# A change to a kernel

A Trainium2 kernel in Tile. Each change is traced through the code before it is run; then its result is given, and at the end why.

## The inputs

From the reference program:

~~~python
D_MODEL = 1024
BATCH = 1
SEQ = 256
DEPTH = 2
GRID_W = 64
CTX_LEN = 256
N_MIXERS = 2
N_POOL_GROUPS = 4
POOL_WINDOWS = (2, 4, 8, 16)
POOL_GROUP_DIM = D_MODEL // N_POOL_GROUPS
HEAD_DIM = 128
N_Q_HEADS = D_MODEL // HEAD_DIM
N_KV_HEADS = 2
Q_PER_KV = N_Q_HEADS // N_KV_HEADS
QKV_DIM = (N_Q_HEADS + 2 * N_KV_HEADS) * HEAD_DIM
ROPE_THETA = 10000.0
Q_BLOCK = 128
D_FF = 4 * D_MODEL
N_MOD = 6
EPS = 1e-6
N_POOL_LAYERS = (DEPTH + 1) // 2
N_ATTN_LAYERS = DEPTH // 2
DEPTH_2 = 4
N_MIXERS_2 = 3
HEAD_DIM_2 = 64
PLE_DIM = 256
D_FF_2 = 4 * D_MODEL
NORM_EPS = 1e-6
NEG_INF = -1e30
REL_BUCKETS = 32
REL_MAX_DIST = 128
REL_HEADS = D_MODEL // HEAD_DIM_2
DA_HEADS = D_MODEL // (2 * HEAD_DIM_2)
DA_IN = 3 * D_MODEL
NSA_HEADS = D_MODEL // HEAD_DIM_2
NSA_KV_GROUPS = 4
NSA_GROUP_SIZE = NSA_HEADS // NSA_KV_GROUPS
NSA_CMP_LEN = 32
NSA_CMP_STRIDE = 16
NSA_CMP_HIDDEN = 256
NSA_SEL_LEN = 64
NSA_TOP_N = 16
NSA_WINDOW = 512
NSA_Q_CHUNK = 64
NSA_FORCE_SCORE = 1e4
def setup_inputs(seed=0):
    out = dict(first_inputs(seed))
    for name, value in second_inputs(seed + 1).items():
        if name != "x":
            out[name + "_2"] = value
    return out
def setup_inputs(seed=0):
    import zlib
    import numpy as np
    out = dict(_drawn_inputs(seed))
    spreads = {}
    factors = {'g_q': 8.0, 'g_k': 8.0, 'da_subln_2': 3.255}
    for name, (base, spread) in spreads.items():
        noise = np.random.default_rng([zlib.crc32(name.encode()), seed]).standard_normal(out[name].shape)
        drawn = base * np.exp(spread * noise) if base else spread * noise
        out[name] = __import__('jax').numpy.asarray(drawn.astype(out[name].dtype))
    for name, factor in factors.items():
        out[name] = (out[name] * factor).astype(out[name].dtype)
    return out
~~~

## The kernel

This version passes the check below. Parts that the changes do not touch are left out, as marked.

~~~python
import math
from contextlib import ExitStack
import numpy as np
import concourse.bass as bass
import concourse.tile as tile
from concourse import mybir
from concourse._compat import with_exitstack
F32 = mybir.dt.float32
F32R = mybir.dt.float32r
BF16 = mybir.dt.bfloat16
AF = mybir.ActivationFunctionType
OP = mybir.AluOpType
AX = mybir.AxisListType
PSUM = bass.MemoryType.PSUM
P = 128
D = 1024
T = 256
EPS = 1e-6
NEG = -1e30
RAW_BUFS = 4
W_BUFS = 8
LEAD = 4
class Unit:
    def __init__(self, hi, lo, stream, index):
        self.hi, self.lo, self.stream, self.index = hi, lo, stream, index
    def done(self):
        self.stream.done_units.add(self.index)
class Stream:
# ... lines 29 to 39 left out
        self.raw = {}
        self.ready = {}
        self.open_units = {}
    def add(self, src, units, split=True):
        if not isinstance(src, tuple):
            src = (tuple(src.shape[1:]), [(lambda v: v, src)])
        b = len(self.blocks)
        self.blocks.append(src)
        self.open_units[b] = len(units)
        for u in units:
            self.units.append((b, u, split))
    def add_rows(self, w, r0, n, c0=0, c1=D):
        for r in range(0, n, 2):
            m = min(2, n - r)
            src = w[r0 + r * P:r0 + (r + m) * P, c0:c1].rearrange("(k p) f -> p k f", p=P)
            self.add(src, [(slice(j, j + 1), slice(0, c1 - c0)) for j in range(m)])
    def add_cols(self, w, c0, c1, step):
        for b0 in range(c0, c1, 2 * step):
            b1 = min(b0 + 2 * step, c1)
            src = w[:, b0:b1].rearrange("(k p) f -> p k f", p=P)
            n = src.shape[1]
            self.add(src, [(slice(0, n), slice(f, min(f + step, b1 - b0))) for f in range(0, b1 - b0, step)])
    def add_cols_inter(self, w, starts, n):
        for b0 in range(0, n, 2 * P):
            at = len(self.units)
            for c0 in starts:
                self.add_cols(w, c0 + b0, c0 + b0 + 2 * P, P)
            got = self.units[at:]
            self.units[at:] = [got[b * 2 + f] for f in range(2) for b in range(len(starts))]
    def add_pairs(self, w, c0, c1, kstep):
        n = w.shape[0] // P
        for k0 in range(0, n, 2 * kstep):
            src = w[k0 * P:(k0 + 2 * kstep) * P, c0:c1].rearrange("(k p) f -> p k f", p=P)
            self.add(src, [(slice(j, j + kstep), slice(0, c1 - c0)) for j in (0, kstep)])
    def add_whole(self, src):
        self.add(src, [None], split=False)
    def ndone(self):
        while self.done_front < len(self.split_ids) and self.split_ids[self.done_front] in self.done_units:
            self.done_front += 1
        return self.done_front
    def pump_loads(self):
        while self.loaded < len(self.blocks):
            b = self.loaded
            free = [i for i, o in enumerate(self.spare_of) if o is None or self.open_units[o] == 0]
            if len(self.raw_ids) < RAW_BUFS or self.open_units[self.raw_ids[-RAW_BUFS]] == 0:
                t = self.k.base.tile([P, 2048], F32, tag="raw", bufs=RAW_BUFS, name=f"raw{b}")
                self.raw_ids.append(b)
            elif free and b < 20:
                t = self.spare[free[0]]
                self.spare_of[free[0]] = b
# ... lines 90 to 97 left out
    def finish_half(self):
        if self.half:
            i, b, v, h3, l3, h4, l4 = self.half
            self.half = None
            self.nc.vector.tensor_sub(l4, v, h4.bitcast(F32))
            self.ready[i] = Unit(h3, l3, self, i)
            self.open_units[b] -= 1
            self.pump_loads()
    def split_one(self):
# ... lines 107 to 114 left out
        self.pump_loads()
        if b not in self.raw:
            return False
        v = self.raw[b]
        if split:
# ... lines 120 to 122 left out
            hi = self.k.base.tile([P, 1024], F32R, tag="wh", bufs=W_BUFS, name=f"wh{i}")
            lo = self.k.base.tile([P, 1024], F32R, tag="wl", bufs=W_BUFS, name=f"wl{i}")
# ... lines 125 to 138 left out
    def get(self):
        i = self.cur
        while self.split <= i:
            assert self.split_one(), (i, self.split, self.done_front)
        if i not in self.ready:
            self.finish_half()
        self.cur += 1
        return self.ready.pop(i)
    def close_whole(self):
        i = self.cur - 1
        self.open_units[self.units[i][0]] -= 1
        self.done_units.add(i)
        self.pump_loads()
class K:
    pass
def bcast_row(ap1d, n):
    return bass.AP(tensor=ap1d.tensor, offset=ap1d.offset, ap=[[0, P], [1, n]])
@with_exitstack
def tile_net(ctx: ExitStack, tc: tile.TileContext, A, out, last="all"):
# ... lines 158 to 162 left out
    base = k.base = ctx.enter_context(tc.tile_pool(name="base", bufs=1))
    psum = ctx.enter_context(tc.tile_pool(name="psum", bufs=1, space=PSUM))
    ws = Stream(k)
    uid = [0]
    def nm(s):
        uid[0] += 1
        return f"{s}_{uid[0]}"
# ... lines 170 to 172 left out
        def __init__(self, gen):
            self.gen, self.wait, self.live = gen, 0, True
        def step(self, w=1.0):
            self.wait -= w
            if self.wait > 0:
                return
            try:
                self.wait = next(self.gen) or 1
            except StopIteration:
                self.live = False
    def start(gen):
        t = Task(gen)
        t.step()
        if t.live:
            bg.append(t)
        return t
    def finish(*tasks):
        for t in tasks:
            while t.live:
                t.wait = 0
                t.step()
            if t in bg:
                bg.remove(t)
    def after(*tasks):
        while any(t.live for t in tasks):
            yield 1
    part = [0.0]
    def tick(w=1.0):
        for t in list(bg):
            t.step(w)
            if not t.live:
                bg.remove(t)
        part[0] += w
        if part[0] < 1:
            return
        part[0] = 0.0
        if hold[0]:
            hold[0] -= 1
        else:
            ws.split_one()
    def bank(tag, shape=(P, 512)):
        bufs = {"acc": 4, "up": 2, "tp": 2}[tag]
        return psum.tile(list(shape), F32, tag=tag, bufs=bufs, name=nm(tag))
    def small(pool, cols, tag, bufs):
        return pool.tile([P, cols], F32, tag=tag, bufs=bufs, name=nm(tag))
    def mm3(ps, lh, ll, rh, rl, st, sp_):
        pe.matmul(ps, lh, rh, start=st, stop=False)
        pe.matmul(ps, lh, rl, start=False, stop=False)
        pe.matmul(ps, ll, rh, start=False, stop=sp_)
    cst = base.tile([P, A["consts"].shape[1]], F32, name="cst")
# ... lines 223 to 228 left out
    ones = base.tile([P, P], F32, name="ones")
    vec.memset(ones, 1.0)
    mhalf = base.tile([P, 64], F32, name="mhalf")
    pool_e.memset(mhalf, -0.5)
    junk = base.tile([P, 1024], BF16, name="junk")
    def sumsq(dst, src):
        n = src.shape[-1]
        act.activation(junk[:, :n], src, AF.Square, scale=1.0 / 32, accum_out=dst)
    def rpow(dst, src):
        pool_e.tensor_tensor(out=dst, in0=src, in1=mhalf[:, :src.shape[-1]], op=OP.pow)
    X = [base.tile([P, D], F32, name=f"x{t}") for t in range(2)]
    wqkv, wo = A["w_qkv"][0], A["w_o"][0]
    def plan_ada(i, blocks, rs=(0, 1)):
        for b in blocks:
            for r in rs:
                ws.add_whole(A["w_ada"][i][r * 512:(r + 1) * 512, b * 512:(b + 1) * 512].rearrange("(k p) f -> p k f", p=P))
    def plan_mlp(w1, w2, after=None, first=True):
        for fb in range(8):
            if fb:
                ws.add_cols(w1, fb * 512, fb * 512 + 512, P)
            elif first:
                ws.add_pairs(w1, 0, 512, 2)
            if after:
                after(fb, 0)
            ws.add_rows(w2, fb * 512, 4)
            if after:
                after(fb, 1)
    def plan_sq(w):
        ws.add_rows(w, 0, 4)
        ws.add_rows(w, 512, 4)
# ... lines 259 to 275 left out
    def plan_nsa_out(w):
        for c in range(2):
            for r in (0, 2):
                parts = [(lambda v, g=g: v[g * 64:(g + 1) * 64],
                          w[(8 * c + 4 * g + r) * 64:(8 * c + 4 * g + r + 2) * 64, :].rearrange("(r d) f -> d r f", d=64))
                         for g in range(2)]
                ws.add(((2, 1024), parts), [(slice(q, q + 1), slice(0, 1024)) for q in range(2)])
    between = {1: (0, 10), 2: (0, 11), 3: (1, 0), 4: (1, 1), 5: (1, 2), 6: (1, 3)}
    def ada_between(fb, r):
        if fb in between:
            i, b = between[fb]
            plan_ada(i, (b,), (r,))
# ... lines 288 to 320 left out
    main = ctx.enter_context(tc.tile_pool(name="main", bufs=1))
    def w2():
        return main.tile([P, 512], F32, tag="w2", bufs=6, name=nm("w2"))
    def u2(dt=F32):
        return main.tile([P, 512], dt, tag="u", bufs=6, name=nm("u"))
    def xT():
        t = main.tile([P, 2, 8, T], F32R, tag="xT", bufs=2, name=nm("xT"))
        return t[:, 0], t[:, 1]
    TOK = [slice(t * P, (t + 1) * P) for t in range(2)]
    HF = [slice(h * 512, (h + 1) * 512) for h in range(2)]
    def rows_phase(n, lhs, on_tile, lead=LEAD, before=None):
        hi, lo = lhs
        acc, us = {}, []
        def do(t, i):
            if i == 0:
                acc[t] = [bank("acc"), bank("acc")]
            if before:
                before(t, i)
            u = us[i]
            for hf in range(2):
                mm3(acc[t][hf], hi[:, i, TOK[t]], lo[:, i, TOK[t]], u.hi[:, 0, HF[hf]], u.lo[:, 0, HF[hf]], i == 0, i == n - 1)
# ... lines 342 to 362 left out
    def post(*args):
        for _ in post_gen(*args):
            pass
# ... lines 366 to 383 left out
                pe.transpose(ps[:, j, :], X[t][:, (hf * 4 + j) * P:(hf * 4 + j + 1) * P], ident)
            hold[0] += 1
            if g8 is None:
                sl = slice(hf * 4, hf * 4 + 4)
                act.activation(hi[:, sl, TOK[t]], ps, AF.Copy)
                vec.tensor_sub(lo[:, sl, TOK[t]], ps, hi[:, sl, TOK[t]].bitcast(F32))
            else:
                for j in range(4):
                    c = hf * 4 + j
                    act.activation(hi[:, c, TOK[t]], ps[:, j, :], AF.Copy, scale=g8[:, c:c + 1])
                for j in range(4):
                    c = hf * 4 + j
                    vec.scalar_tensor_tensor(lo[:, c, TOK[t]], ps[:, j, :], g8[:, c:c + 1], hi[:, c, TOK[t]].bitcast(F32),
                                             op0=OP.mult, op1=OP.subtract)
            if hf == 0:
                yield 1
    def mlp(xt, ready, on_tile, extra=None, us0=None):
        hi, lo = xt
        acc, tasks = {}, [None, None]
        for fb in range(8):
            U = []
            if fb == 0:
                us = us0 or [ws.get() for _ in range(4)]
                U = [(u2(F32R), u2(F32R)) for _ in range(2)]
                sqs = []
                if us0:
                    hold[0] += 4
                def sq_T(t):
                    tp = bank("tp", (P, 4, P))
                    for f in range(4):
                        pe.transpose(tp[:, f, :], sqs[t][:, f * P:(f + 1) * P], ident)
                    for p2 in range(2):
                        src = tp[:, 2 * p2:2 * p2 + 2, :]
                        h, l = (x.rearrange("p (f t) -> p f t", f=2)[:, :, TOK[t]] for x in U[p2])
                        act.activation(h, src, AF.Copy)
                        vec.tensor_sub(l, src, h.bitcast(F32))
                for t in range(2):
                    finish(ready[t])
                    ps = bank("up")
                    for n in range(4):
                        for j in range(2):
                            c = 2 * n + j
                            mm3(ps, hi[:, c, TOK[t]], lo[:, c, TOK[t]], us[n].hi[:, j, :], us[n].lo[:, j, :], c == 0, c == 7)
                        if t:
                            us[n].done()
                        if t and n == 2:
                            sq_T(0)
                        tick()
                    r, q = w2(), w2()
                    act.activation(r, ps, AF.Relu)
                    vec.scalar_tensor_tensor(q, ps, 0.0, r, op0=OP.max, op1=OP.mult)
                    sqs.append(q)
            else:
                for f in range(4):
                    u = ws.get()
                    if f % 2 == 0:
                        bk = bank("up")
                    for c in range(8):
                        mm3(bk[:, (f % 2) * T:(f % 2 + 1) * T], u.hi[:, c, :], u.lo[:, c, :], hi[:, c, :], lo[:, c, :], c == 0, c == 7)
                        if c == 3:
                            tick()
                    u.done()
                    if f % 2:
                        U.append(usplit(bk))
                    tick()
            if extra:
                extra(fb, 0)
            def down(t, f, u):
                uh, ul = U[f // 2]
                o = (f % 2) * T + t * P
                if t not in acc:
                    acc[t] = [bank("acc"), bank("acc")]
                for hf in range(2):
                    mm3(acc[t][hf], uh[:, o:o + P], ul[:, o:o + P], u.hi[:, 0, HF[hf]], u.lo[:, 0, HF[hf]],
                        fb == 0 and f == 0, fb == 7 and f == 3)
            if fb == 0:
                us = [ws.get() for _ in range(4)]
                for t in range(2):
                    for f in range(4):
                        if f == 2 and not t:
                            sq_T(1)
                        down(t, f, us[f])
                        if t:
                            us[f].done()
                        tick()
            elif fb < 7:
                for f in range(4):
                    u = ws.get()
                    down(0, f, u)
                    tick()
                    down(1, f, u)
                    u.done()
                    tick()
            else:
                us = [ws.get() for _ in range(4)]
                for t in range(2):
                    for f in range(4):
                        down(t, f, us[f])
                        if t:
                            us[f].done()
                        if f == 3:
                            hold[0] += 1
                        tick()
                    tasks[t] = start(on_tile(t, acc[t]))
            if extra:
                extra(fb, 1)
        return tasks
    def usplit(ps):
        r, q = w2(), w2()
        h, l = u2(F32R), u2(F32R)
        act.activation(r, ps, AF.Relu)
        vec.scalar_tensor_tensor(q, ps, 0.0, r, op0=OP.max, op1=OP.mult)
        act.activation(h, q, AF.Copy)
        vec.tensor_sub(l, q, h.bitcast(F32))
        return h, l
    adas, blk1 = ExitStack(), ExitStack()
    adap = adas.enter_context(tc.tile_pool(name="adap", bufs=1, side="right"))
    gtp = blk1.enter_context(tc.tile_pool(name="gtp", bufs=1, side="right"))
    def gain_half(ap1d, hf):
        t = adap.tile([P, 512], F32, tag="gh", bufs=2, name=nm("gh"))
        sp.dma_start(t, bcast_row(ap1d[hf * 512:(hf + 1) * 512], 512))
        return t
    cc = adap.tile([16, 3, P], F32, name="cc")
    for s in range(2):
        sp.dma_start(cc[8 * s:8 * s + 8, 0, :], (A["c"][0] if s == 0 else A["c_ctx"]).rearrange("(k p) -> k p", p=P))
    C = [gtp.tile([P, D], F32, tag="c", bufs=2, name=f"c{t}") for t in range(2)]
    ws.paused = True
    wtag = [0]
    def wtile():
        wtag[0] += 1
        return base.tile([P, 1024], F32R, tag=("wl", "wh")[wtag[0] % 2], bufs=W_BUFS, name=nm("wt")).bitcast(F32)
    pm = [wtile()[:, :544] for _ in range(2)]
    spare = main.tile([P, 2, 2048], F32R, tag="xT", bufs=2, name="spare").bitcast(F32)
    ws.spare = [spare[:, i] for i in range(2)]
    ws.spare_of = [None, None]
    for t in range(2):
        sp.dma_start(X[t], A["x"][0, t * P:(t + 1) * P, :])
    for j in range(2):
        sp.dma_start(pm[j], A["poolm"][:, j * 544:(j + 1) * 544])
    for t in range(2):
        sp.dma_start(C[t], A["ctx"][0, t * P:(t + 1) * P, :])
    g32 = u2()[:32, :P]
    sp.dma_start(g32[0:16, :], A["g_mix_pre"].rearrange("l (c p) -> (l c) p", p=P))
    sp.dma_start(g32[16:32, :], A["g_mlp_pre"].rearrange("l (c p) -> (l c) p", p=P))
    ws.pump_loads()
    bts = [adap.tile([12, 512], F32, tag="bt", bufs=1, name="bt0")]
    act.dma_start(bts[0], A["b_ada"][0].rearrange("(b f) -> b f", f=512))
    emat = adap.tile([12, 56], F32, name="emat")
    act.dma_start(emat, A["emat"])
    sil = adap.tile([P, 8, 32], F32, name="sil")
    cols = adap.tile([P, 4, 8, 2], F32, name="cols")
    cols0 = adap.tile([P, 2, 8, 2], F32, name="cols0")
    gT1 = adap.tile([P, 32], F32, name="gT1")
    gT2 = base.tile([P, 4, 4, 8], F32, name="gT2")
    epsc = base.tile([P, 1], F32, name="epsc")
    vec.memset(epsc, EPS)
    pool_e.memset(sil, 0.0)
    XC = X + C
    act.activation(cc[:, 1], cc[:, 0], AF.Tanh, scale=0.5)
# ... lines 543 to 546 left out
    def ada(i, b, use, tag="tp", pace=False):
        ps = bank(tag)
        raw = ws.get()
# ... lines 550 to 557 left out
        raw = ws.get()
# ... lines 559 to 562 left out
        act.activation(m4, ps, AF.Copy)
        if pace is not None:
            yield 1
        use(m4, b % 2)
    def as_rows(put, sels=(0, 1), tag="tp"):
        def use(m4, half):
            for s in sels:
                ps = bank(tag)
                pe.matmul(ps, (selx, selc)[s], m4, start=True, stop=True)
                put(s, half, ps)
        return use
    def as_cols(n, g8=None, tag="tp", cols=cols):
        def use(m4, half):
            ps = bank(tag, (P, 4, 2))
            for j in range(4):
                pe.matmul(ps[:, j, :], m4[:, j * P:(j + 1) * P], sel2, start=True, stop=True)
            dst = cols[:, n, half * 4:half * 4 + 4, :]
            if g8 is None:
                vec.tensor_copy(dst, ps)
            else:
                vec.scalar_tensor_tensor(dst, ps, 1.0, g8[:, half * 4:half * 4 + 4].unsqueeze(2).to_broadcast([P, 4, 2]),
                                         op0=OP.add, op1=OP.mult)
        return use
    def stats(xt):
        m = small(base, 1, "st_m", 4)
        v = small(base, 1, "st_v", 4)
        r = small(base, 1, "st_r", 8)
        sumsq(m, xt)
        vec.tensor_scalar(v, m, EPS, None, op0=OP.add)
        rpow(r, v)
        return r
# ... lines 594 to 599 left out
        def turned(hf):
            ps = bank(early or "tp", (P, 4, P))
            for j in range(4):
                pe.matmul(ps[:, j, :], xt[:, (hf * 4 + j) * P:(hf * 4 + j + 1) * P], dg, start=True, stop=True)
            return ps
# ... lines 605 to 630 left out
    dram = ctx.enter_context(tc.tile_pool(name="dram", bufs=1, space=bass.MemoryType.DRAM))
    biasd = dram.tile([16, P, T], F32, name="biasd")
    bcd = dram.tile([P, 512], F32, name="bcd")
    rb = u2()[:16, :384]
    peT = base.tile([P, 2, 16], F32, name="peT")
    lams = base.tile([1, 3, 2, 2], F32, name="lams")
    sg = base.tile([P, 2, 2], F32, name="sg")
    lamc = base.tile([P, 4], F32, name="lamc")
# ... lines 639 to 696 left out
    def expand_bias():
        act.dma_start(biasd, bass.AP(tensor=rb.tensor, offset=rb.offset + 127, ap=[list(rb.ap[0]), [-1, P], [1, T]]))
# ... lines 699 to 709 left out
    def pool(ps, l0, m0, l1, m1):
        pe.matmul(ps[:, 0:136], l0, m0, start=True, stop=False)
        pe.matmul(ps[:, 120:136], l1, m1[:, 0:16], start=False, stop=True)
        pe.matmul(ps[:, 136:256], l1, m1[:, 16:136], start=True, stop=True)
    def pooled(s, g):
        ps = bank("up", (P, 2, T))
        for cq in range(2):
            c = slice((2 * g + cq) * P, (2 * g + cq + 1) * P)
            pool(ps[:, cq, :], XC[2 * s][:, c], pmr[2 * s][:, g, :], XC[2 * s + 1][:, c], pmr[2 * s + 1][:, g, :])
        act.activation(dT[s][g // 2][:, g % 2], ps, AF.Copy)
    def pooled_ones(j):
        ps = bank("up", (P, 2, T))
        for g in range(2):
            pool(ps[:, g, :], ones, pm4[j][:, g, 0, :], ones, pm4[j][:, g, 1, :])
        act.activation(csum[:, 2 * j:2 * j + 2, :], ps, AF.Copy)
    def modulate_pooled(s, g):
        d, w = dT[s][g // 2][:, g % 2], w2()
        for cq in range(2):
            c = 2 * g + cq
            o = w[:, cq * T:(cq + 1) * T]
            act.activation(o, csum[:, g, :], AF.Copy, scale=cols0[:, 0, c, s:s + 1])
            vec.scalar_tensor_tensor(d[:, cq, :], d[:, cq, :], cols0[:, 1, c, s:s + 1], o, op0=OP.mult, op1=OP.add)
        return d
    def put_gate(dst, gain, sels=None):
        halves = {}
        def load(hf):
            halves[hf] = gain_half(gain, hf)
        def put(s, half, ps):
            vec.tensor_mul(dst[s][:, HF[half]], ps, halves[half])
        return load, put
    def gput(s, half, ps):
        vec.tensor_mul(GT1[s][:, HF[half]], ps, gh[half])
    open_ada = []
    def ada_end():
        for g in open_ada:
            next(g, None)
        open_ada.clear()
        tick()
    def ada_with(b, use, *work):
        g = ada(0, b, use, pace=True)
        next(g)
        ada_end()
        for w in work[:1]:
            w()
        next(g)
        for w in work[1:]:
            w()
        open_ada.append(g)
    acc, ds = {}, {}
    def mix(s, *gs):
        def do():
            for g in gs:
                if g % 2 == 0:
                    acc[s, g // 2] = [bank("up" if s and g == 0 else "acc") for _ in range(2)]
                d = ds[s, g]
                for t in range(2):
                    for q in range(2):
                        pe.matmul(acc[s, g // 2][t][:, (g % 2) * T:(g % 2 + 1) * T], d[:, q, TOK[t]],
                                  wp4[g // 2][:, g % 2, q, :], start=q == 0, stop=q == 1)
        return do
    nx = {}
    xt = {0: xT()}
    def modulated(x, dst, t, s, n, early=None, lag=2):
        return norm_T(x, dst, TOK[t], lambda c: cols[:, n + 1, c, s:s + 1], lambda c: cols[:, n, c, s:s + 1], early, lag)
    def pools(s, *gs):
        return lambda: [pooled(s, g) for g in gs]
    def post_parts(t):
        return post_gen(C[t], [acc[1, hf][t] for hf in range(2)], GT1[1], epsc)
    def post_t(s, t):
        post(XC[2 * s + t], [acc[s, hf][t] for hf in range(2)], GT1[s], epsc)
# ... lines 780 to 829 left out
    GT2 = [gtp.tile([P, D], F32, tag="gt", bufs=2, name=f"gt2_{s}") for s in range(2)]
    g2load, g2put = put_gate(GT2, A["g_mlp_post"][0])
    ready_c = []
    def context_T(t):
        yield 8 + 8 * t
        yield from modulated(C[t], xt[1], t, 1, 0, lag=4)
# ... lines 836 to 838 left out
    def extra_x(fb, r):
# ... lines 840 to 845 left out
        elif fb < 7:
            if r == 0:
                i, b = between[fb]
                if fb == 3:
                    bts.append(adap.tile([12, 512], F32, tag="bt", bufs=1, name="bt1"))
# ... lines 851 to 856 left out
    def ada_use(g):
        yield 2
        next(g, None)
    hT = {}
    def chain0(s):
        def chain(t, ys):
            post(XC[2 * s + t], ys, GT2[s], epsc)
            yield 16 + 8 * t if s == 0 else 4
            if t == 0:
                hT[s] = xT()
            yield from modulated(XC[2 * s + t], hT[s], t, s, 2, lag=6 if s == 0 else 4)
        return chain
# ... lines 869 to 880 left out
    lp = l1.enter_context(tc.tile_pool(name="l1", bufs=1))
    gk = lp.tile([P, P], F32, name="gk")
    rg = lp.tile([P, 2, 2, 2, P], F32, name="rg")
# ... lines 884 to 900 left out
    def roped(dst, src, j, t, n):
        w = w2()[:, :n * P]
        d3 = dst.rearrange("p (h d) -> p h d", d=P)
        s3 = src.rearrange("p (h d) -> p h d", d=P)
        vec.tensor_mul(d3, s3, rg[:, j, 0, t, :].unsqueeze(1).to_broadcast([P, n, P]))
        s5 = src.rearrange("p (h a b d) -> p h a b d", a=2, b=2, d=32)
        w5 = w.rearrange("p (h a b d) -> p h a b d", a=2, b=2, d=32)
        g5 = rg[:, j, 1, t, :].rearrange("p (a b d) -> p a b d", a=2, b=2)
        for b in range(2):
            vec.tensor_mul(w5[:, :, :, b, :], s5[:, :, :, 1 - b, :],
                           g5[:, :, b, :].unsqueeze(1).to_broadcast([P, n, 2, 32]))
        vec.tensor_add(dst, dst, w)
    def head_rstd(dst, ps, n):
        q = w2()[:, :n * P]
        act.activation(q, ps, AF.Square)
        vec.reduce_sum(dst, q.rearrange("p (h d) -> p h d", d=P), axis=AX.X)
        vec.tensor_scalar(dst, dst, 1.0 / P, EPS, op0=OP.mult, op1=OP.add)
        rpow(dst, dst)
    qT = lp.tile([P, 8, T], F32, name="qT")
    sq = lp.tile([P, 2, 8], F32, name="sq")
# ... lines 921 to 941 left out
    kT = gtp.tile([P, 2, 512], F32, tag="c", bufs=2, name="kT")
    V = gtp.tile([P, 4, 256], F32, tag="c", bufs=2, name="V")
# ... lines 944 to 1004 left out
    GTr[0] = gtp.tile([P, D], F32, tag="gt", bufs=2, name="gtr")
    GT2l[0] = gtp.tile([P, D], F32, tag="gt", bufs=2, name="gt2l")
# ... lines 1007 to 1021 left out
    at = []
# ... lines 1023 to 1029 left out
    def chain1(t, ys):
        post(X[t], ys, GTr[0], epsc)
        yield 2
        if t == 0:
            hT[2] = xT()
        yield from modulated(X[t], hT[2], t, 0, 0)
    def before_o(t, j):
        if t == 0:
            finish(at[j], at[8 + j])
# ... lines 1039 to 1042 left out
    def mixer_in(i, t):
        if t == 0:
            xin[i] = xT()
        yield from to_T(t, xin[i], gT2[:, i, 0])
        def rstd():
            yield 3
            m = small(base, 1, "mi_m", 4)
            sumsq(m, X[t])
            vec.tensor_scalar(m, m, EPS, None, op0=OP.add)
            rpow(rr[i][t], m)
        rr[i][t] = small(base, 2, "mi_r", 4)[:, 0:1]
        rtask[i, t] = start(rstd())
    def chain2(t, ys):
        post(X[t], ys, GT2l[0], epsc)
        if last == "l1":
            return
        yield 2
        yield from mixer_in(0, t)
# ... lines 1061 to 1072 left out
    b2 = ctx.enter_context(tc.tile_pool(name="b2", bufs=1))
    def gain_of(i, j):
        g = b2.tile([P, D], F32, tag="gain", bufs=1, name=nm("gain"))
        sp.dma_start(g, bcast_row(A["norm_g_2"][i, j], D))
        return g
    def bias_pair(h0, step=1):
        b = b2.tile([P, 2, T], F32, tag="bias", bufs=3, name=nm("bias"))
        act.dma_start(b, biasd[h0:h0 + step + 1:step].rearrange("h p j -> p h j"))
        return b
    def rstd_rows(i, pool):
        Rb = pool.tile([P, 2, T], F32, tag="Rb", bufs=1, name=nm("Rb"))
        def task():
            yield 1
            yield from after(rtask[i, 0], rtask[i, 1])
            yield 1
            d = w2()
            for t in range(2):
                vec.tensor_scalar(d[:, TOK[t]], ident, rr[i][t], None, op0=OP.mult)
            yield 1
            ps = bank("tp", (P, T))
            pe.matmul(ps, ones, d[:, :T], start=True, stop=True)
            act.activation(Rb[:, 0, :], ps, AF.Copy)
            act.activation(Rb[:, 1, :], ps, AF.Copy, scale=0.125)
        return Rb[:, 0, :], Rb[:, 1, :], task
    def cols_unit(xt, tag="up", m=P, every=4, on_tick=None, w=1.0):
        hi, lo = xt
        u = ws.get()
        ps = bank(tag, (P, T))
        for c in range(8):
            mm3(ps[:m], u.hi[:, c, :], u.lo[:, c, :], hi[:, c, :], lo[:, c, :], c == 0, c == 7)
            if c < 7 and c % every == every - 1:
                tick(w)
                if on_tick:
                    on_tick()
        u.done()
        return ps
    def softmax(s, bias, w, nm4, z4, j):
        for sl, bl, o in ((slice(0, 256), bias[:, 0:256], 1), (slice(256, 384), bias[:, 128:256], 0)) if bias.shape[-1] == T \
                else ((slice(0, 256), bias[:, 0:256], 1), (slice(256, 384), bias[:, 256:384], 0)):
            vec.tensor_tensor_reduce(out=w[:, sl], in0=s[:, sl], in1=bl, scale=-1.0, scalar=3e38, op0=OP.add, op1=OP.min,
                                     accum_out=nm4[:, j + o:j + o + 1])
            act.activation(w[:, sl], w[:, sl], AF.Exp, bias=nm4[:, j + o:j + o + 1], scale=-1.0,
                           accum_out=z4[:, j + o:j + o + 1])
    def scores(qT, kT, rows):
        s = bank("acc", (P, 384))
        pe.matmul(s[:, 0:256], qT[rows, 128:256], kT[rows, 0:256], start=True, stop=True)
        pe.matmul(s[:, 256:384], qT[rows, 0:128], kT[rows, 0:128], start=True, stop=True)
        return s
    def transposed(w, mk):
        tp = bank("tp", (P, 384))
        pe.transpose(tp[:, 0:128], w[:, 256:384], ident)
        pe.transpose(tp[:, 128:256], w[:, 0:128], ident)
        pe.transpose(tp[:, 256:384], w[:, 128:256], ident)
        pt = mk()
        act.activation(pt[:, :384], tp, AF.Copy)
        return pt
    def put_oT(oT, f, ps):
        act.activation(oT[0][:, f, :], ps, AF.Copy)
        vec.tensor_sub(oT[1][:, f, :], ps, oT[0][:, f, :].bitcast(F32))
    def v_phase(i, ready, rows, before=None):
        Vt = [[u2(), u2()] for _ in range(2)]
        def on_tile(t, acc):
            finish(rtask[i, t])
            for hf in range(2):
                act.activation(Vt[t][hf], acc[hf], AF.Copy, scale=rr[i][t])
            return
            yield
        def bef(t, j):
            if j == 0:
                finish(ready[t])
            if t and not j:
                rows_task.append(start(rows()))
            if before:
                before(t, j)
# ... lines 1147 to 1150 left out
    HALF = [slice(0, 64), slice(64, 128)]
    def diff_attn(i, ia, ready, pool):
# ... lines 1153 to 1157 left out
        def head(h, qT, kT):
            if h + 2 < 8:
                biases[h + 2] = bias_pair(2 * h + 4)
            b = biases[h]
            st = small(pool, 16, "da_st", 4)
            W = []
            yield 1.5
            for c in range(2):
                s = scores(qT, kT, HALF[c])
                w = w2()
                softmax(s, b[:, c, :], w, st[:, 0:4], st[:, 4:8], 2 * c)
                W.append(w)
                yield 0.5
            vec.reciprocal(st[:, 8:12], st[:, 4:8])
            vec.tensor_scalar(st[:, 10:12], st[:, 10:12], neglam[ia], None, op0=OP.mult)
            for sl, o in ((slice(0, 256), 1), (slice(256, 384), 0)):
                vec.tensor_scalar(W[0][:, sl], W[0][:, sl], st[:, 8 + o:9 + o], None, op0=OP.mult)
                vec.scalar_tensor_tensor(W[0][:, sl], W[1][:, sl], st[:, 10 + o:11 + o], W[0][:, sl], op0=OP.mult, op1=OP.add)
            yield 2.0
            pt = transposed(W[0], w2)
            yield 1.0
            o = bank("tp", (P, 2, P))
            v = [Vt[t][h // 4][:, (h % 4) * P:(h % 4 + 1) * P] for t in range(2)]
            pe.matmul(o[:, 0, :], pt[:, 0:128], v[0], start=True, stop=True)
            pe.matmul(o[:, 1, :], pt[:, 128:256], v[0], start=True, stop=False)
            pe.matmul(o[:, 1, :], pt[:, 256:384], v[1], start=False, stop=True)
            m = small(pool, 4, "da_m", 4)
            on = w2()
            for t in range(2):
                act.activation(on[:, t * P:(t + 1) * P], o[:, t, :], AF.Square, accum_out=m[:, t:t + 1])
            vec.tensor_scalar(m[:, 0:2], m[:, 0:2], 1.0 / P, EPS, op0=OP.mult, op1=OP.add)
            rpow(m[:, 2:4], m[:, 0:2])
            yield 1.0
            for t in range(2):
                vec.tensor_scalar(on[:, t * P:(t + 1) * P], o[:, t, :], m[:, 2 + t:3 + t], None, op0=OP.mult)
            yield 1.0
            tp = bank("tp", (P, T))
            for t in range(2):
                pe.transpose(tp[:, TOK[t]], on[:, t * P:(t + 1) * P], ident)
            g = sg[:, 1, ia:ia + 1]
            act.activation(oT[0][:, h, :], tp, AF.Copy, scale=g)
            vec.scalar_tensor_tensor(oT[1][:, h, :], tp, g, oT[0][:, h, :].bitcast(F32), op0=OP.mult, op1=OP.subtract)
        for h in range(8):
            qk = []
            for R in (Rq, Rb):
                ps = cols_unit(xin[i], every=2, w=0.5)
                t_ = pool.tile([P, T], F32, tag="qk", bufs=6, name=nm("qk"))
                vec.tensor_mul(t_, ps, R)
                qk.append(t_)
                tick(0.5)
            heads.append(start(head(h, *qk)))
        return oT, heads
    def fox_attn(i, ready, pool):
        bf = pool.tile([16, 1], F32, tag="bf", bufs=1, name="bf")
        sp.dma_start(bf, A["fox_b_f_2"][0].rearrange("(h o) -> h o", o=1))
        cd = dram.tile([16, T], F32, name="cd")
        cq = small(pool, 32, "fcq", 1).rearrange("p (t h) -> p t h", t=2)
        Rb, Rq, rows = rstd_rows(i, pool)
        Vt = v_phase(i, ready, rows)
        def decay_pair(p):
            b = b2.tile([P, 2, T], F32, tag="bias", bufs=3, name=nm("ck"))
            act.dma_start(b, bass.AP(tensor=cd.tensor, offset=cd.offset + 2 * p * T, ap=[[0, P], [T, 2], [1, T]]))
            return b
        cks = {}
        def forget(ps):
            z, e, lf = (pool.tile([16, T], F32, tag="fz", bufs=3, name=nm("fz")) for _ in range(3))
            vec.tensor_mul(z, ps[:16], Rb[:16])
            vec.tensor_scalar(z, z, bf, None, op0=OP.add)
            vec.scalar_tensor_tensor(e, z, -1.0, z, op0=OP.mult, op1=OP.max)
            act.activation(e, e, AF.Exp, scale=-1.0)
            act.activation(e, e, AF.Ln, bias=1.0)
            yield 1
            vec.scalar_tensor_tensor(lf, z, 0.0, e, op0=OP.min, op1=OP.subtract)
            yield 2
            tp = bank("tp", (P, 2, 16))
            for t in range(2):
                pe.transpose(tp[:, t, :], lf[:, TOK[t]], ident[:16, :16])
            lt = small(pool, 32, "flt", 1).rearrange("p (t h) -> p t h", t=2)
            vec.tensor_copy(lt, tp)
            yield 1
            c_ps = bank("tp", (P, 2, 16))
            pe.matmul(c_ps[:, 0, :], tri, lt[:, 0, :], start=True, stop=True)
            pe.matmul(c_ps[:, 1, :], ones, lt[:, 0, :], start=True, stop=False)
            pe.matmul(c_ps[:, 1, :], tri, lt[:, 1, :], start=False, stop=True)
            vec.tensor_copy(cq, c_ps)
            ct = bank("tp", (P, T))
            pe.matmul(ct[:16, 0:128], lt[:, 0, :], tri, start=True, stop=True)
            pe.matmul(ct[:16, 128:256], lt[:, 0, :], ones, start=True, stop=False)
            pe.matmul(ct[:16, 128:256], lt[:, 1, :], tri, start=False, stop=True)
            nct = pool.tile([16, T], F32, tag="nct", bufs=1, name="nct")
            vec.tensor_scalar(nct, ct[:16, :], -1.0, None, op0=OP.mult)
            yield 1
            act.dma_start(cd, nct)
            yield 3
            for p in range(2):
                cks[p] = decay_pair(p)
            yield 2
        ft = start(forget(cols_unit(xin[i], m=16)))
        oT = xT()
        tasks = []
        def pair(f, qT, kT):
            yield from after(ft)
            if f + 2 < 8:
                cks[f + 2] = decay_pair(f + 2)
            ck = cks[f]
            W, dcs = [], []
            st = small(pool, 16, "fx_st", 4)
            for c in range(2):
                h = 2 * f + c
                dc = pool.tile([P, 384], F32, tag="dc", bufs=4, name=nm("dc"))
                dcs.append(dc)
                pool_e.tensor_scalar(dc[:, 0:256], ck[:, c, :], cq[:, 1, h:h + 1], None, op0=OP.add)
                pool_e.tensor_scalar(dc[:, 256:384], ck[:, c, 0:128], cq[:, 0, h:h + 1], None, op0=OP.add)
                pool_e.tensor_tensor(out=dc[:, 128:384].rearrange("p (a b) -> p a b", a=2),
                                     in0=dc[:, 128:384].rearrange("p (a b) -> p a b", a=2),
                                     in1=amask.unsqueeze(1).to_broadcast([P, 2, P]), op=OP.add)
            yield 2
            for c in range(2):
                s = scores(qT, kT, HALF[c])
                w = w2()
                softmax(s, dcs[c], w, st[:, 0:4], st[:, 4:8], 2 * c)
                W.append(w)
                yield 1
            vec.reciprocal(st[:, 8:12], st[:, 4:8])
            for c in range(2):
                for sl, o in ((slice(0, 256), 1), (slice(256, 384), 0)):
                    vec.tensor_scalar(W[c][:, sl], W[c][:, sl], st[:, 8 + 2 * c + o:9 + 2 * c + o], None, op0=OP.mult)
            yield 3
            pts = [transposed(w, w2) for w in W]
            yield 2
            o = bank("up", (P, T))
            for c in range(2):
                h = 2 * f + c
                v = [Vt[t][h // 8][:, (h % 8) * 64:(h % 8 + 1) * 64] for t in range(2)]
                pe.matmul(o[HALF[c], :], v[0], pts[c][:, 0:256], start=True, stop=False)
                pe.matmul(o[HALF[c], 128:256], v[1], pts[c][:, 256:384], start=False, stop=True)
            put_oT(oT, f, o)
        for f in range(8):
            qk = []
            for R in (Rq, Rb):
                ps = cols_unit(xin[i])
                t_ = pool.tile([P, T], F32, tag="qk", bufs=6, name=nm("qk"))
                vec.tensor_mul(t_, ps, R)
                qk.append(t_)
                tick()
            tasks.append(start(pair(f, *qk)))
        return oT, tasks
    def nsa_attn(i, ready, pool, asc):
        hi, lo = xin[i]
        gts = pool.tile([P, 2, 48], F32, tag="gts", bufs=1, name="gts")
        bcs = pool.tile([P, 2, 16, 16], F32, tag="bcs", bufs=1, name="bcs")
        sp.dma_start(bcs.rearrange("p q h n -> p (q h n)"), bcd)
        cw2 = pool.tile([P, 2, 64], F32, tag="cw2", bufs=1, name="cw2")
        sp.dma_start(cw2, A["nsa_cmp_w2_2"][0, 1].rearrange("(m p) d -> p m d", p=P))
        kd = pool.tile([P, 2, 2, 64], F32, tag="kd", bufs=1, name="kd")
        for u in range(2):
            sp.dma_start(kd[:, :, u, :], A["nsa_cmp_w2_2"][0, 0].rearrange("(m p) d -> p m d", p=P))
        Rb, Rq, rows = rstd_rows(i, pool)
        us = [ws.get() for _ in range(4)]
        Vs = []
        for t in range(2):
            finish(ready[t])
            ps = bank("up")
            for n in range(4):
                for j in range(2):
                    c = 2 * n + j
                    mm3(ps, hi[:, c, TOK[t]], lo[:, c, TOK[t]], us[n].hi[:, j, :], us[n].lo[:, j, :], c == 0, c == 7)
                if t:
                    us[n].done()
                tick()
                if t and n == 1:
                    rt = start(rows())
            finish(rtask[i, t])
            v = u2()
            act.activation(v, ps, AF.Copy, scale=rr[i][t])
            Vs.append(v)
        dsc = ExitStack()
        dpool = dsc.enter_context(tc.tile_pool(name="nsad", bufs=1))
        Ds, dts = [], []
        def put(D3, c, ps):
            yield from after(rt)
            w = w2()[:, :T]
            vec.tensor_mul(w, ps, Rb)
            vec.tensor_copy(D3[HALF[0], 2 * c, 0:256], w[HALF[0], :])
            vec.tensor_copy(D3[HALF[1], 2 * c + 1, 0:255], w[HALF[1], 1:256])
            yield 2
            act.dma_start(D3[HALF[1], 2 * c, 0:255], w[HALF[0], 1:256])
            act.dma_start(D3[HALF[0], 2 * c + 1, 0:256], w[HALF[1], :])
        for j in range(2):
            Dt = dpool.tile([P, 4, 18, 16], F32, tag="D", bufs=2, name=nm("D"))
            D3 = Dt.rearrange("p g a b -> p g (a b)")
            pool_e.memset(D3[:, :, 255:288], 0.0)
            for c in range(2):
                ps = cols_unit(xin[i])
                dts.append(start(put(D3, c, ps)))
                tick()
            Ds.append(Dt)
        X_ = {}
        oT = dx = xT()
        def tokens(j):
            yield 1
            yield from after(*dts)
            yield 2
            for a in range(2):
                w = w2()
                vec.tensor_tensor(out=w.rearrange("p (j g n) -> p j g n", j=8, g=4),
                                  in0=Ds[j][:, :, a:a + 16, 0:16:2].rearrange("p g n j -> p j g n"),
                                  in1=peT[:, j, 8 * a:8 * a + 8].unsqueeze(2).unsqueeze(3).to_broadcast([P, 8, 4, 16]), op=OP.add)
                o = 4 * j + 2 * a
                h, l = (x[:, o:o + 2, :].rearrange("p a b -> p (a b)") for x in dx)
                act.activation(h, w, AF.Copy)
                yield 1
                vec.tensor_sub(l, w, h.bitcast(F32))
                X_[j, a] = (h, l)
        KD = []
        for j in range(2):
            kx = pool.tile([P, 2, T], F32, tag="KD", bufs=2, name=nm("KD"))
            for c in range(2):
                ps = cols_unit(xin[i])
                vec.tensor_mul(kx[:, c, :], ps, Rb)
                if c == 0:
# ... lines 1379 to 1383 left out
        def gelu(hid):
# ... lines 1385 to 1398 left out
            g = pool.tile([P, 2, 64], F32, tag="gel", bufs=2, name=nm("gel"))
# ... lines 1400 to 1402 left out
        def compressed_kv(tasks):
# ... lines 1404 to 1408 left out
            k_ = kv["k"] = pool.tile([P, 2, 32], F32, tag="kc", bufs=1, name="kc")
# ... lines 1410 to 1427 left out
            kv["v"] = pool.tile([P, 4, 64], F32, tag="vc", bufs=1, name="vc")
# ... lines 1429 to 1443 left out
        late = asc.enter_context(tc.tile_pool(name="nsal", bufs=1))
        def gates(ps):
            w = w2()
            vec.tensor_mul(w[:48, :T], ps[:48], Rb[:48])
            yield 2
            tp = bank("tp", (P, 2, 48))
            for t in range(2):
                pe.transpose(tp[:, t, :], w[:48, TOK[t]], ident[:48, :48])
            act.activation(gts, tp, AF.Tanh, scale=0.5)
            vec.tensor_scalar(gts, gts, 1.0, 0.5, op0=OP.add, op1=OP.mult)
# ... lines 1454 to 1457 left out
        HEADS = [(8 * (e // 4) + e % 4, 4) for e in range(8)]
        biases = {e: bias_pair(*HEADS[e]) for e in range(2)}
        qs = []
        def compressed(c):
# ... lines 1462 to 1467 left out
            s = late.tile([P, 2, 2, 4, 16], F32, tag="cs", bufs=1, name=nm("cs"))
# ... lines 1469 to 1478 left out
            pc = late.tile([P, 2, 2, 4, 32], F32, tag="pc", bufs=1, name=nm("pc"))
# ... lines 1480 to 1494 left out
            t_ = late.tile([P, 2, T], F32, tag="pcT", bufs=2, name=nm("pcT"))
            act.activation(t_, tp, AF.Copy)
            pcT[c] = t_
        ctask = {}
        ob = {}
        def item(e, c, j):
            h = HEADS[e][0] + 4 * c
            g = h // 4
            if c == 0 and j == 0 and e + 2 < 8:
                biases[e + 2] = bias_pair(*HEADS[e + 2])
            st = small(late, 8, "ns_st", 8)
# ... lines 1506 to 1515 left out
            yield 2
            if e not in ob:
                ob[e] = bank("acc" if e < 4 else "up", (P, T))
            o = ob[e]
            gs = j * T + g * 64
            pe.matmul(o[HALF[c], :], Vs[0][:, gs:gs + 64], pt[:, 0:256], start=j == 0, stop=False)
            pe.matmul(o[HALF[c], 128:256], Vs[1][:, gs:gs + 64], pt[:, 256:384], start=False, stop=False)
            if c == 1 and j == 1:
                finish(ctask[e // 4])
                r = h % 4
# ... lines 1526 to 1531 left out
        def next_item():
            if todo:
                e, c, j = todo.pop(0)
                tasks[e].append(start(item(e, c, j)))
        for e in range(8):
# ... lines 1537 to 1539 left out
            t_ = late.tile([P, T], F32, tag="qk", bufs=6, name=nm("qk"))
            vec.tensor_mul(t_, ps, Rq)
            qs.append(t_)
            tick()
            next_item()
# ... lines 1545 to 1548 left out
        todo += [(e, c, j) for e in range(4, 8) for c in range(2) for j in range(2)]
        while todo:
            tick()
            next_item()
        return oT, tasks
    def layer(i, ready):
        lay, asc, psc_ = ExitStack(), ExitStack(), ExitStack()
        lpool = lay.enter_context(tc.tile_pool(name=f"lay{i}", bufs=1))
        pool = asc.enter_context(tc.tile_pool(name=f"mix{i}", bufs=1))
        g1 = gain_of(i, 1)
        pT = [lpool.tile([P, 512], F32R, tag="pT", bufs=2, name=nm("pT")) for _ in range(2)]
        def ple_in():
            pt_ = w2()
            act.dma_start(pt_.rearrange("p (t f) -> p t f", t=2), A["p_2"][i, 0].rearrange("(t p) f -> p t f", p=P))
            yield 5
            tp = bank("tp", (P, 2, T))
            for c in range(2):
                for t in range(2):
                    pe.transpose(tp[:, c, TOK[t]], pt_[:, t * T + c * P:t * T + (c + 1) * P], ident)
            src = tp.rearrange("p c t -> p (c t)")
            act.activation(pT[0], src, AF.Copy)
            vec.tensor_sub(pT[1], src, pT[0].bitcast(F32))
# ... lines 1571 to 1586 left out
            def eps_col():
                yield 3
                m = small(base, 1, "mi_m", 4)
                sumsq(m, X[t])
                vec.tensor_scalar(ecol[t][:, 0:1], m, EPS, None, op0=OP.add)
                vec.scalar_tensor_tensor(ecol[t][:, 1:2], ecol[t][:, 0:1], EPS, ecol[t][:, 0:1], op0=OP.mult, op1=OP.mult)
            start(eps_col())
        def before(t, j):
            if t == 0:
                finish(*(tasks[j] if isinstance(tasks[j], list) else [tasks[j]]))
# ... lines 1597 to 1604 left out
        pool = psc_.enter_context(tc.tile_pool(name=f"ple{i}", bufs=1))
        finish(ple_task)
        pp = [pool.tile([P, D], F32, tag="pp", bufs=2, name=nm("pp")) for _ in range(2)]
        us = [ws.get() for _ in range(2)]
        for t in range(2):
            for hf in range(2):
                ps = bank("up")
                for c in range(2):
                    o = c * T + t * P
                    mm3(ps, pT[0][:, o:o + P], pT[1][:, o:o + P], us[c].hi[:, 0, HF[hf]], us[c].lo[:, 0, HF[hf]], c == 0, c == 1)
                    if t and hf:
                        us[c].done()
                act.activation(pp[t][:, HF[hf]], ps, AF.Copy, scale=0.5)
# ... lines 1618 to 1620 left out
        def chain_mlp(t, ys):
            post(X[t], ys, g3, ecol[t][:, 1:2])
            if t == 0:
                xr[0] = xT()
            yield 3
            yield from to_T(t, xr[0], None)
        ready = mlp(box["xt"], ready, chain_mlp)
        def chain_ple(t, ys):
            for hf in range(2):
                w = w2()
                act.activation(w, ys[hf], AF.Tanh, scale=0.5)
                vec.scalar_tensor_tensor(w, w, 1.0, pp[t][:, HF[hf]], op0=OP.add, op1=OP.mult)
                vec.tensor_add(X[t][:, HF[hf]], X[t][:, HF[hf]], w)
            if i == 3:
                sp.dma_start(out[0, t * P:(t + 1) * P, :], X[t])
                return
            yield 3
            yield from mixer_in(i + 1, t)
        def before_ple(t, j):
            if j == 0:
                finish(ready[t])
# ... lines 1642 to 1651 left out
def _bucket(d):
    n = np.maximum(d, 0)
    nf = np.maximum(n, 1).astype(np.float32)
    large = 16 + (np.log(nf / np.float32(16)) / np.float32(math.log(8)) * np.float32(16)).astype(np.int32)
    return np.where(n < 16, n, np.minimum(large, 31))
# ... lines 1657 to 1706 left out
_INS = ["x", "c", "ctx", "c_ctx", "w_ada", "b_ada", "g_mix_pre", "g_mix_post", "g_mlp_pre", "g_mlp_post", "w_pool",
# ... lines 1708 to 1710 left out
_OUTS = [((1, 256, 1024), "float32")]
def _build(nc, inputs, outs, last="all"):
    arrays, A = {}, {}
    for name, a in list(inputs.items()) + list(_consts().items()):
        a = np.ascontiguousarray(a)
        arrays[f"in_{name}_dram"] = a
        A[name] = nc.dram_tensor(f"in_{name}_dram", a.shape, mybir.dt.from_np(a.dtype), kind="ExternalInput").ap()
    (shape, dtype), = outs
    out = nc.dram_tensor("out_0_dram", shape, mybir.dt.from_np(np.dtype(dtype)), kind="ExternalOutput").ap()
    with tile.TileContext(nc) as tc:
        tile_net(tc, A, out, last)
    return arrays
def kernel(**inputs):
    import concourse.bacc as bacc
    from concourse.bass_utils import run_bass_kernel_spmd
    nc = bacc.Bacc("TRN2", target_bir_lowering=False, num_devices=1)
    arrays = _build(nc, {n: inputs[n] for n in _INS}, _OUTS)
    r = run_bass_kernel_spmd(nc, [arrays], core_ids=[0])
    return r.results[0]["out_0_dram"]
~~~

## The check

Each version is built for the chip and then run in the instruction-level simulator with its race detector on. The run must end, and the outputs must be finite and agree with the reference within bounds. A version can fail by a data race, a semaphore race, a deadlock, NaN or inf, wrong values, a read of memory that it has not written, or a refusal by the build. The simulator fills memory that was never written with NaN and refuses most reads of bytes that still belong to an earlier tile. Tile gives a tile its slot at its first write; tiles of one tag take their slots in the order in which the code first writes them, while other ready work may be reordered; a deadlock over slots is found when the kernel is built.

## Change 1, to the kernel above

~~~diff
--- before.py
+++ after.py
@@ -460,7 +460,7 @@
                 us = [ws.get() for _ in range(4)]
                 for t in range(2):
                     for f in range(4):
-                        if f == 2 and not t:
+                        if f == 3 and not t:
                             sq_T(1)
                         down(t, f, us[f])
                         if t:
@@ -1234,7 +1234,7 @@
                 pe.transpose(tp[:, t, :], lf[:, TOK[t]], ident[:16, :16])
             lt = small(pool, 32, "flt", 1).rearrange("p (t h) -> p t h", t=2)
             vec.tensor_copy(lt, tp)
-            yield 1
+            yield 2
             c_ps = bank("tp", (P, 2, 16))
             pe.matmul(c_ps[:, 0, :], tri, lt[:, 0, :], start=True, stop=True)
             pe.matmul(c_ps[:, 1, :], ones, lt[:, 0, :], start=True, stop=False)
@@ -1255,8 +1255,11 @@
         ft = start(forget(cols_unit(xin[i], m=16)))
         oT = xT()
         tasks = []
+        scored = [0]
         def pair(f, qT, kT):
             yield from after(ft)
+            while scored[0] < f:
+                yield 1
             if f + 2 < 8:
                 cks[f + 2] = decay_pair(f + 2)
             ck = cks[f]
@@ -1282,7 +1285,9 @@
             for c in range(2):
                 for sl, o in ((slice(0, 256), 1), (slice(256, 384), 0)):
                     vec.tensor_scalar(W[c][:, sl], W[c][:, sl], st[:, 8 + 2 * c + o:9 + 2 * c + o], None, op0=OP.mult)
-            yield 3
+            yield 2
+            scored[0] += 1
+            yield 1
             pts = [transposed(w, w2) for w in W]
             yield 2
             o = bank("up", (P, T))
@@ -1296,7 +1301,7 @@
             qk = []
             for R in (Rq, Rb):
                 ps = cols_unit(xin[i])
-                t_ = pool.tile([P, T], F32, tag="qk", bufs=6, name=nm("qk"))
+                t_ = pool.tile([P, T], F32, tag="qk", bufs=12, name=nm("qk"))
                 vec.tensor_mul(t_, ps, R)
                 qk.append(t_)
                 tick()
~~~

### Trace

1. The hunks in order.
 - `mlp`, fb == 0: `sq_T(1)` moves from before `down(0, 2)` to before `down(0, 3)`. It touches one "tp" bank, `sqs[1]` (tag w2) and the t = 1 columns of `U`.
 - `forget`: `yield 1` becomes `yield 2` between the copy into `lt` and `c_ps`.
 - `pair`: a Python counter `scored` is added, and pair f polls until it reaches f.
 - `pair`: `yield 3` becomes `yield 2`, `scored[0] += 1`, `yield 1`.
 - Tag "qk" of fox_attn goes from 6 to 12 slots, each [P, 256] fp32 = 1 KiB, so +6 KiB per partition.

2. Does any `down` read columns that `sq_T(1)` has not written? `down(t, f, u)` reads `uh[:, o:o + P]` with o = (f % 2)*256 + t*128. For t = 0 that is 0..127 or 256..383, which are TOK[0] columns written by `sq_T(0)`. The t = 1 columns are first read at `down(1, 0)`, after f == 3 of t = 0. Closed by `if f == 3 and not t:`.

3. `forget`, by ticks from its start: 0, 1, then 3 (`tp`), 5 (`c_ps`), 6 (`act.dma_start(cd, nct)`), 9 (`cks[0]`, `cks[1]`), 11 end. `lt` is still written before it is read in code. Every pair still begins with `yield from after(ft)`, so `cks` and `cq` exist by then.

4. Can `scored` spin for ever inside `finish`, which steps only its own task? `finish` on pair j needs scored >= j. `before` finishes `tasks[j]` when t == 0; for j = 0, 1, ... each earlier pair has then ended and counted itself. No endless Python loop in that order.

5. Pace of the pairs. `cols_unit` with every = 4 ticks once (c = 3), and the loop ticks once after each R, so one f costs 4 ticks and pair f starts at tick 4(f+1): pair 0 at 4, pair 3 at 16, pair 7 at 32. Pair 0 leaves `after(ft)` at 11, scores at 13 and 14, normalises at 15 and counts at 17. Pair 1 enters at 17, scores at 19 and 20, and counts at 23. The period is now 6: pair 3 enters at 29, pair 4 at 35, pair 5 at 41, pair 6 at 47, pair 7 at 53. When the projection loop ends at 32, pairs 4 to 7 have not scored.

6. Does "qk" run short? Twelve slots hold six pairs. The tiles of f = 6 are written near ticks 26 to 28 and reuse pair 0's, last read at 14; those of f = 7 near 30 to 32 reuse pair 1's, last read at 20. No slot cycle there. For "bias" (3 slots), `cks[f + 2]` takes the slot of pair f-1, whose reads are already coded. "dc" and "fx_st" now have fewer live tiles than before. The SBUF total cannot be formed, since pools are partly left out.

7. Which PSUM tag do late scores need? `scores` does `s = bank("acc", (P, 384))`, and "acc" has four slots. The output projection's `do` does `acc[t] = [bank("acc"), bank("acc")]` at i == 0, first written by the `mm3` after `before`. `acc[0]` and `acc[1]` together hold all four until i = n - 1.

8. When is `acc[1]` first written? The loop in `rows_phase` is left out; its `lead=LEAD` with LEAD = 4 indicates that t = 1 trails t = 0 by four rows, so `do(1, 0)` falls around `do(0, 4)`. Before the change, pair 7 would issue its scores at about ticks 34 and 35, early in that phase. Now pair 4 enters at about 35 and is pushed through by `finish` at j = 4. Even with two ticks per row, `do(1, 0)` falls near tick 42, while pairs 6 and 7 cannot score before pair 5 has counted. The change makes their scores follow `acc[1]` in code.

9. Follow pair 6: its score tile needs an "acc" slot after `acc[1]` has taken the last two. Those are freed only after `do(·, 7)`, whose `mm3` reads `hi[:, 7, ...]`, the `oT` row from pair 7, with row 6 also needed. Both come through `scores`. The score waits for the accumulators, and the accumulators wait for the score. The Trainium skill's PSUM page gives eight banks per partition, and 4 + 2 + 2 slots use them all, so no other bank exists.

10. Forecast: a slot cycle on "acc", found when the kernel is built. It is certain if the left-out row loop trails by LEAD; only an order that finishes all of t = 0 first would escape it. The wider "qk" covers the backlog in SBUF but not the banks the delayed scores need.

Verdict before the run: it deadlocks (chance of passing: 13 in 100).

### Result

The version deadlocked.

~~~text
DeadlockException: Deadlock detected!
Tile raw284_15524 (needed by I-15525, InstDMACopy from kernel.py::95) is waiting for a slot of tag 'raw' of pool 'base' (bufs=4); all of that tag's slots are held by raw280_14994, raw281_15089, raw282_15184, raw283_15285.
Tile dc_1569_15515 (needed by I-15516, InstTensorScalarPtr from kernel.py::1272) is waiting for a slot of tag 'dc' of pool 'mix2' (bufs=4); all of that tag's slots are held by dc_1543_15384, dc_1544_15388, dc_1557_15450, dc_1558_15454.
Tile acc_1547_15403 (needed by I-15404, InstMatmult from kernel.py::1118) is waiting for a slot of tag 'acc' of pool 'psum' (bufs=4); all of that tag's slots are held by acc_1521_15271, acc_1522_15272, acc_1545_15392, acc_1546_15393.
If the tiles on a line above must be live at the same time, raise bufs= for their tag or give some of them another tag.
  line 1732, in kernel: arrays = _build(nc, {n: inputs[n] for n in _INS}, _OUTS)
  line 1725, in _build: with tile.TileContext(nc) as tc:
~~~

## Trying a fix

Steps 8 and 9 found it: `acc_1547` is the score tile; the held `acc_1521`/`acc_1522` and `acc_1545`/`acc_1546` are likely `acc[0]` and `acc[1]`. The late `scored[0] += 1` is at fault; waits for `dc_1569` and `raw284` likely follow. Counting must follow the second softmax directly.

~~~diff
--- before.py
+++ after.py
@@ -1280,4 +1280,5 @@
                 w = w2()
                 softmax(s, dcs[c], w, st[:, 0:4], st[:, 4:8], 2 * c)
+                scored[0] += c
                 W.append(w)
                 yield 1
@@ -1287,5 +1288,4 @@
                     vec.tensor_scalar(W[c][:, sl], W[c][:, sl], st[:, 8 + 2 * c + o:9 + 2 * c + o], None, op0=OP.mult)
             yield 2
-            scored[0] += 1
             yield 1
             pts = [transposed(w, w2) for w in W]
~~~

A pair now counts three ticks after entry. From tick 11 the entries are 14, 17, 20, 23, 26, 29 and 32, so pair 7 scores at 34 and 35, as in the passing kernel, before `acc[1]`. The count still precedes each successor, and only pairs that scored advance it. The tag w2 has fewer overlapping pairs than before the change. What remains is the 6 KiB for "qk" and any cycle elsewhere that this deadlock hid. Chance of passing: 87 in 100.

The patched version passed the check.

The run confirms that counting at the second score breaks the cycle and that the rest builds and runs in the simulator; the patched version was not run on a chip. The patch cures the fault; the spacing drops from six ticks to three. "Counting must follow" is too strong: another early enough point would do. "Steps 8 and 9 found it" passes over pair 5, blocked first. "fewer overlapping pairs" holds only for the peak. Counting a pair from its first score until its last read of `pts`, four overlap at tick 18 before the change and three at most in the patched version. Once the early pairs are past, the passing kernel's spacing of four ticks gives two at a time and the patched spacing of three gives three.

## Why change 1 failed

Tiles of one tag take their slots in the order of the code, as the stated check says, so background scores that need "acc" have to be coded before `acc[1]` when its rows in turn need their `oT`. Before the change no pair waited for another: each entered on its own start once `forget` had ended, and pair 7 scored at 34 and 35.

On a chip. The build stops while the instructions are being ordered, so no program exists and nothing reaches a chip.

The trace in hindsight. Steps 7 to 9 decided it: late scores against four "acc" slots held by both accumulator pairs.

Step 9, "Follow pair 6", holds for pair 6, but pair 6 is not the first blocked pair. The numbering of the names has two more pairs after the blocked score, and the first of them makes no `ck` tile, so it has f >= 6; the blocked score is pair 5's. Step 5's own pace puts pair 5's scores at 43 and 44, unless `finish` pushes it sooner, after step 8's tick 42.

Steps 8 and 10 rested on the left-out loop of `rows_phase`; the message settles that `acc[1]` was taken before pair 5 scored. With the patched version's period of 3, pair 7 scores at 34 and 35 again.

To carry over. When a change makes background tasks wait for one another, recount the tick at which the last of them takes its PSUM tile, and compare it with the point where the next phase takes the remaining slots of that tag and then needs those tasks' results.
